# A change to a kernel

A Trainium2 kernel in Tile. Each change is traced through the code before it is run; then its result is given, and at the end why.

## The inputs

From the reference program:

~~~python
D_MODEL = 2048
BATCH = 1
SEQ = 512
DEPTH = 2
ROPE_THETA = 10000.0
ROPE_DIM = 64
Q_BLOCK = 128
NORM_EPS = 1e-6
NEG_INF = -1e30
DA_HEADS = 4
DA_QK_DIM = 64
DA_V_DIM = 128
DA_WIDTH = DA_HEADS * DA_V_DIM
DA_SUBLN_EPS = 1e-5
SW_HEADS = 16
SW_KV_HEADS = 2
SW_HEAD_DIM = 64
SW_WINDOW = 128
SW_WIDTH = SW_HEADS * SW_HEAD_DIM
SW_KV_WIDTH = SW_KV_HEADS * SW_HEAD_DIM
MLA_HEADS = 4
MLA_NOPE_DIM = 128
MLA_ROPE_DIM = 64
MLA_V_DIM = 128
MLA_Q_RANK = 512
MLA_KV_RANK = 512
MLA_WIDTH = MLA_HEADS * MLA_V_DIM
D_MIX = DA_WIDTH + SW_WIDTH + MLA_WIDTH
IN_SPLITS = (
    2 * DA_HEADS * DA_QK_DIM, 2 * DA_HEADS * DA_QK_DIM, DA_WIDTH, DA_WIDTH,
    SW_WIDTH, SW_KV_WIDTH, SW_KV_WIDTH, SW_WIDTH,
    MLA_Q_RANK, MLA_KV_RANK, MLA_ROPE_DIM, MLA_WIDTH,
)
D_IN = 5952
DEPTH_2 = 1
D_MIX_2 = D_MODEL
POOL_WIDTH = D_MIX_2 // 2
SSM_WIDTH = D_MIX_2 - POOL_WIDTH
POOL_WINDOWS = (2, 4, 8, 16)
N_POOL_GROUPS = len(POOL_WINDOWS)
POOL_GROUP = POOL_WIDTH // N_POOL_GROUPS
def setup_inputs(seed=0):
    out = dict(first_inputs(seed))
    for name, value in second_inputs(seed + 1).items():
        if name != "x":
            out[name + "_2"] = value
    return out
def setup_inputs(seed=0):
    import zlib
    import numpy as np
    out = dict(_drawn_inputs(seed))
    spreads = {}
    factors = {'diff_subln_w': 2.817,
     'sink_logits': 4.522,
     'mla_q_norm_w': 8.0,
     'mla_kv_norm_w': 8.0,
     'norm_gain_2': 8.0,
     'pool_scale_2': 23.295,
     'a_re_2': 64.0,
     'a_im_2': 62.968,
     'log_dt_2': 64.0,
     'b_re_2': 64.0,
     'b_im_2': 64.0,
     'c_re_2': 64.0,
     'c_im_2': 64.0,
     'final_gain_2': 7.711,
     'p_2': 8.0,
     'w_ple_2': 8.0,
     'w_ple_gate_2': 8.0}
    for name, (base, spread) in spreads.items():
        noise = np.random.default_rng([zlib.crc32(name.encode()), seed]).standard_normal(out[name].shape)
        drawn = base * np.exp(spread * noise) if base else spread * noise
        out[name] = __import__('jax').numpy.asarray(drawn.astype(out[name].dtype))
    for name, factor in factors.items():
        out[name] = (out[name] * factor).astype(out[name].dtype)
    return out
~~~

## The kernel

This version passes the check below. Parts that the changes do not touch are left out, as marked.

~~~python
import heapq
import math
from collections import deque
from contextlib import ExitStack
import concourse.bass as bass
import concourse.tile as tile
from concourse import mybir
F32 = mybir.dt.float32
F32R = mybir.dt.float32r
I32 = mybir.dt.int32
AF = mybir.ActivationFunctionType
ALU = mybir.AluOpType
# ... lines 13 to 15 left out
P = 128
S = 512
D = 2048
KT = D // P
NT = S // P
DEPTH = 2
EPS = 1e-6
# ... lines 23 to 25 left out
TWO_PI = 2.0 * math.pi
# ... lines 27 to 36 left out
def _cols():
# ... lines 38 to 50 left out
    for half in range(2):
        ch[f"bg{half}"] = r(B_G + 512 * half, 512)
# ... lines 53 to 56 left out
class K:
    def __init__(self, tc, ctx, t, out):
# ... lines 59 to 63 left out
        self.cp = pool("const", 1)
        self.wp = pool("wst", WBUFS)
        self.up = pool("u", UBUFS)
        self.sp = pool("small", 24)
        self.bp = pool("big", 1)
        self.dp = pool("scratch", 1, space=DRAM)
        self.pp = pool("pp", 4, space=PSUM)
# ... lines 71 to 73 left out
        self.urgent, self.att, self.bg, self.bg2 = deque(), deque(), [], []
        self.att_acc, self.att_gap = 0.0, 1.0
        self.now = 0
        self.sbusy = self.tbusy = False
# ... lines 78 to 84 stand in the diff
    def nm(self, s):
        self.n += 1
        return f"{s}{self.n}"
    def u(self, dt=F32, shape=None, name="u"):
        return self.up.tile(shape or [P, 512], dt, tag="u", name=self.nm(name))
    def small(self, n=1, dt=F32, name="s"):
        return self.sp.tile([P, n], dt, tag=f"s{n}", name=self.nm(name))
    def bank(self, tag, dt=F32, shape=None):
        pool = {"pp": self.pp, "t": self.pt}.get(tag, self.ps)
        return pool.tile(shape or [P, 512], dt, tag=tag, name=self.nm(tag))
    def step(self, ns):
        self.pe += ns
        while self.pe >= STEP_NS:
            self.pe -= STEP_NS
            self.tick()
    def run_urgent(self):
        while self.urgent:
            self.urgent.popleft()()
    def tick(self):
        self.now += 1
        self.run_urgent()
        if self.att:
            self.att_acc += 1
            while self.att and self.att_acc >= self.att_gap:
                self.att_acc -= self.att_gap
                self.run_urgent()
                self.att.popleft()()
        for q in (self.bg, self.bg2):
            while q and q[0][0] <= self.now:
                self.pop(q)
    def pop(self, q):
        self.run_urgent()
        if q is self.att:
# ... lines 118 to 121 left out
        if f is not None and f() is False:
# ... lines 123 to 125 left out
    def chain(self, fs, gap=1.0, delay=0.0, q=None):
        self.n += 1
        heapq.heappush(self.bg if q is None else q, (self.now + delay + gap, self.n, list(fs), gap))
    def drain(self, q):
        while q:
            self.pop(q)
        self.run_urgent()
    def drain_for(self, xs):
        while None in xs:
            self.pop(self.bg)
        self.run_urgent()
    def until(self, m):
        while m not in self.chained:
            self.pop(self.bg)
        self.run_urgent()
    def att_start(self, slots, steps, delay=0):
# ... lines 142 to 144 left out
    def split(self, src, hi, lo):
        self.nc.scalar.copy(hi, src)
        self.urgent.append(lambda: self.nc.vector.tensor_tensor(out=lo, in0=src, in1=hi, op=ALU.subtract))
    def split_u(self, src, shape=None):
        hi, lo = self.u(F32R, shape, "hi"), self.u(F32R, shape, "lo")
        self.split(src, hi, lo)
        return hi, lo
    def rsqrt_list(self, out, ss, scale, eps, n):
        nc = self.nc
        st = {}
        def first():
            mk = (lambda x: self.small(n, F32, x)) if n <= 8 else (lambda x: self.u(F32, [P, n], x))
            st["v"], st["y"], st["w"] = mk("rv"), mk("ry"), mk("rw")
            v, y = st["v"], st["y"]
            out.append(y)
            nc.vector.tensor_scalar(out=v, in0=ss, scalar1=scale, scalar2=eps, op0=ALU.mult, op1=ALU.add)
            nc.vector.tensor_scalar(out=y.bitcast(I32), in0=v.bitcast(I32), scalar1=-0.5, scalar2=1597463007.0,
                                    op0=ALU.mult, op1=ALU.add)
# ... lines 163 to 167 left out
        return [first, it, it, it]
    def rsqrt(self, ss, scale, eps, n):
        out = []
# ... lines 171 to 176 stand in the diff
        a = off + i * size
        return self.t[self.t["_packsrc"][name]][a:a + size].rearrange("(p c) -> p c", p=P)
    def units(self, name):
        _, n, nk, cols = self.t["_pack"][name]
        return n * self.per(name), 512 // cols, cols
    def plan(self, name):
        self.order += [(name, i, False) for i in range(self.units(name)[0])]
    def per(self, name):
        _, _, nk, cols = self.t["_pack"][name]
        return nk // (512 // cols)
    def plan_loads(self):
        at, self.loads = [], []
        for j, (name, i, _) in enumerate(self.order):
            if i % self.per(name) == 0:
                x = len(at)
                self.loads.append((at[x - RAWBUFS] if x >= RAWBUFS else 0, name, i))
# ... lines 193 to 199 stand in the diff
            _, nk, cols = self.units(name)
            n = nk * cols
            self.nc.sync.dma_start(raw[:, :n * per], self.piece_ap(name, i // per))
            for x in range(per):
# ... lines 204 to 211 stand in the diff
        if resident:
            hi, lo = self.u(F32R, name="rh"), self.u(F32R, name="rl")
        else:
            hi = self.wp.tile([P, 512], F32R, tag="whi", name=self.nm("whi"))
            lo = self.wp.tile([P, 512], F32R, tag="wlo", name=self.nm("wlo"))
            hi, lo = hi[:, :nk * cols], lo[:, :nk * cols]
        w = self.rowscale.get(name)
        if w is not None:
            w = w[:, i:i + 1]
            nc.scalar.activation(out=hi, in_=raw, func=AF.Copy, scale=w)
        else:
            nc.scalar.copy(hi, raw)
        def low():
            if w is not None:
# ... lines 226 to 231 stand in the diff
                                     for k in range(nk)], resident))
    def ahead(self, n=AHEAD):
        while self.n_split < len(self.order) and sum(not r[3] for r in self.ready) < n:
            self.split_unit()
    def take(self, name, i):
        if not self.ready:
            self.ahead()
            self.run_urgent()
        while self.ready[0][0] != name:
            self.kept.append(self.ready.popleft())
# ... lines 242 to 244 left out
    def pieces(self, name):
        n, nk, cols = self.units(name)
        for i in range(n):
            w = self.take(name, i)
            self.ahead()
            yield i * nk, cols, w, i == n - 1
    def proj_cm(self, name, mov, ncol, evac, hook=None):
        banks = None
        for k0, cols, w, last in self.pieces(name):
            n = cols // P
            if hook is not None and k0 % 2 == 0:
                hook(k0)
            if banks is None:
                banks = [self.bank("pp") for _ in range(n)]
            for j in range(n):
                o = banks[j][:, :ncol]
                c = slice(j * P, (j + 1) * P)
                for kk, (hi, lo) in enumerate(w):
                    mh, ml = mov(k0 + kk)
                    self.mm3(o, (hi[:, c], lo[:, c]), (mh, ml), k0 + kk == 0, last and kk == len(w) - 1)
                if last:
                    evac(j, banks[j])
                self.step(len(w) * 3 * (ncol / 2.4 + 3))
    def proj_tm(self, name, stat, ms, evac, hook=None):
        banks = None
        for k0, cols, w, last in self.pieces(name):
            if hook is not None and k0 % 2 == 0:
                hook(k0)
            if banks is None:
                banks = [self.bank("pp") for _ in ms]
            for m, b in zip(ms, banks):
                for kk, x in enumerate(w):
                    self.mm3(b[:, :cols], stat(k0 + kk, m), x, k0 + kk == 0, last and kk == len(w) - 1)
                if last:
                    evac(m, b)
                self.step(len(w) * 3 * (cols / 2.4 + 3))
# ... lines 281 to 285 left out
    def bmov(self, kt, t0=0, n=S):
        return self.B[:, 0, kt, t0:t0 + n], self.B[:, 1, kt, t0:t0 + n]
    def bstat(self, kt, m):
        return self.bmov(kt, m * P, P)
    def load(self, name, shape, dt=F32):
        x = self.cp.tile(shape, dt, tag=name, name=name)
        self.nc.sync.dma_start(x, self.t[name])
        return x
    def constants(self):
        nc = self.nc
        self.ident = self.load("c_ident", [P, P])
        self.B = self.bp.tile([P, 2, KT, S], F32R, tag="B", name="B")
        self.junk = self.cp.tile([P, 512], mybir.dt.bfloat16, tag="junk", name="junk")
        self.cols = self.load("p_cols", [P, 96])
        c = self.cols
# ... lines 301 to 303 left out
        for l in range(DEPTH):
            for n in IN_CHUNKS:
                self.rowscale[f"{n}_{l}"] = c[:, 32 + 16 * l:48 + 16 * l]
# ... lines 307 to 319 stand in the diff
        dots = self.small(4)
        nc.vector.tensor_reduce(out=dots, in_=prod, op=ALU.add, axis=AX.X)
        nc.scalar.activation(out=dots, in_=dots, func=AF.Exp)
        self.neglam = self.cp.tile([P, 2], F32, tag="neglam", name="neglam")
        self.subln = self.cp.tile([P, 2], F32, tag="subln", name="subln")
        for l in range(DEPTH):
            li = 0.8 - 0.6 * math.exp(-0.3 * l)
            nc.vector.scalar_tensor_tensor(out=self.neglam[:, l:l + 1], in0=dots[:, 2 * l + 1:2 * l + 2],
                                           scalar=-li, in1=dots[:, 2 * l:2 * l + 1],
                                           op0=ALU.add, op1=ALU.subtract)
            nc.vector.tensor_scalar_mul(self.subln[:, l:l + 1], c[:, l:l + 1], 1.0 - li)
# ... lines 331 to 354 stand in the diff
                c = rest
            else:
                e = math.floor(math.log2(rest))
# ... lines 358 to 366 stand in the diff
        nc.scalar.activation(out=c, in_=r, func=AF.Sin, scale=0.5)
        nc.vector.scalar_tensor_tensor(out=c, in0=c, scalar=-2.0, in1=c, op0=ALU.mult, op1=ALU.mult)
        nc.vector.tensor_scalar_add(c, c, 1.0)
    def table(self, row):
        tb = [self.u(name="tab") for _ in range(4)]
        for c in range(4):
            self.nc.sync.dma_start(tb[c], row[:, c * 512:(c + 1) * 512].to_broadcast([P, 512]))
# ... lines 374 to 388 stand in the diff
            if c == 0:
                st["ss"] = self.small(4)
            for i in (c, c + 1):
                self.sumsq(xt[i], st["ss"][:, i:i + 1])
            if after_sq:
                after_sq(c)
# ... lines 395 to 409 stand in the diff
        return [lambda: sq(0), lambda: sq(2), rs, lambda: sc(0), lambda: sc(2)] + \
            [lambda c=c: tr(c) for c in range(4)]
    def first_norm(self, x):
# ... lines 413 to 429 stand in the diff
        nc.scalar.activation(out=g, in_=b[:, :n], func=AF.Tanh, scale=0.5)
        nc.vector.scalar_tensor_tensor(out=g, in0=g, scalar=1.0, in1=b[:, :n], op0=ALU.add, op1=ALU.mult)
        return g
    def rope_lists(self, raws, fins):
        nc = self.nc
        sws = []
        def swap():
            for raw in raws:
                sw = self.u(name="sw")
                sws.append(sw)
                for q in range(4):
                    nc.sync.dma_start(sw[32 * q:32 * q + 32, :], raw[32 * (q ^ 1):32 * (q ^ 1) + 32, :])
        def mult(j):
            nc.gpsimd.tensor_tensor(out=sws[j], in0=sws[j], in1=self.sinT, op=ALU.mult)
            nc.vector.tensor_tensor(out=raws[j], in0=raws[j], in1=self.cosT, op=ALU.mult)
        def fin(j):
            nc.vector.tensor_tensor(out=raws[j], in0=raws[j], in1=sws[j], op=ALU.add)
            fins[j](raws[j])
        out = [swap, None, None]
        for j in range(len(raws)):
            out += [lambda j=j: mult(j), lambda j=j: fin(j)]
        return out
    def to_split(self, dst, i):
        def f(x):
            dst[i] = self.split_u(x)
        return f
    def pipe(self, units):
        slots = []
# ... lines 458 to 471 left out
    def sw_unit(self, l, g, pp2, i, q, kd, v, yr):
        nc = self.nc
        scale = 64 ** -0.5
        k0 = max(i - 1, 0)
# ... lines 476 to 478 left out
        st = {}
        def scores():
            p, mx = [], self.small(4, name="mx")
# ... lines 482 to 551 left out
    def causal_pt(self, p, i, pts):
# ... lines 553 to 557 left out
        for jp in range(i // 2 + 1):
            nj = min(2, i + 1 - 2 * jp)
            src = b[:, 2 * jp * P:(2 * jp + nj) * P].rearrange("p (j t) -> p j t", j=nj)
# ... lines 561 to 574 left out
    def da_units(self, l, h, qk, va, done):
        nc = self.nc
        scale = 64 ** -0.5
# ... lines 578 to 613 left out
    def mla_units(self, h, qk, vc, done):
        nc = self.nc
        scale = 192 ** -0.5
# ... lines 617 to 620 left out
        for i in range(NT):
            n = (i + 1) * P
            st = {}
            def scores(i=i, st=st):
                qn, qr, kn, kr = qk()
                st["sm"] = self.small(1, name="sm")
                b = st["b"] = self.bank(f"s{e}")
                self.causal_scores(b, i, [(qn, kn), ([x[r] for x in qr], [x[r] for x in kr])])
                st["mx"] = self.causal_max(b, i, scale)
            def exps(st=st, n=n):
                st["p"] = self.causal_exp(st["b"], st["mx"], n, scale, st["sm"])
# ... lines 632 to 647 left out
            units.append((scores, exps, norm, trans, av))
        return units
    def cm_norm_list(self, xs, n, eps, cols, after):
        nc = self.nc
        st = {"sq": []}
        def sq(j):
            s = self.u(name="sq")
            nc.scalar.activation(out=s, in_=xs[j], func=AF.Square)
            st["sq"].append(s)
        def ssum():
# ... lines 658 to 660 left out
            b = st["b"] = self.bank("t")
            for m in range(NT):
                for j, s in enumerate(st["sq"]):
                    nc.tensor.matmul(b[:, m:m + 1], s[:, m * P:(m + 1) * P], self.ones[:, :1],
                                     start=j == 0, stop=j == len(xs) - 1)
        def rs():
            self.tbusy = False
            r = self.rsqrt(st["b"][:, :NT], 1.0 / n, eps, NT)
            d = st["d"] = self.u(shape=[P, NT, P], name="dg")
            nc.vector.tensor_tensor(out=d, in0=self.ident[:, None, :].to_broadcast([P, NT, P]),
                                    in1=r[:, :, None].to_broadcast([P, NT, P]), op=ALU.mult)
        def spread():
            b = self.bank("t")
            nc.tensor.matmul(b, self.ones, st["d"].rearrange("p m t -> p (m t)"), start=True, stop=True)
            st["r"] = self.u(name="dr")
            nc.scalar.copy(st["r"], b)
        def fin(j):
            nc.vector.scalar_tensor_tensor(out=xs[j], in0=xs[j], scalar=cols[j], in1=st["r"],
# ... lines 679 to 685 stand in the diff
           "uqn", "uqr", "ukn", "ukv", "cg", "wo0", "wo1")
        self.plan_tail(f"wo2_{l}", f"wo3_{l}")
    def plan_tail(self, name, last):
        for i in range(0, KT, 2):
            self.order += [(name, i, False), (name, i + 1, False)]
            if i >= KT - RESIDENT:
                self.order += [(last, i - KT + RESIDENT, True), (last, i - KT + RESIDENT + 1, True)]
        self.order += [(last, i, False) for i in range(RESIDENT, KT)]
    def layer(self, l):
        nc = self.nc
        nm = lambda c: f"{c}_{l}"
        full = lambda kt: self.bmov(kt)
# ... lines 698 to 701 left out
            def f(j, b):
                if half == 0:
                    raws[j] = self.u(name="raw")
                nc.scalar.copy(raws[j][:, 256 * half:256 * half + 256], b[:, :256])
            return f
        def k_dup(x):
            ds = []
            for g in range(2):
# ... lines 710 to 712 left out
                ds.append(d)
            def f():
                for g in range(2):
                    kd[g] = self.split_u(ds[g])
            self.chain([f], 3)
        def v_trans():
            tb = self.bank("t")
            for m in range(NT):
                nc.tensor.transpose(tb[:, m * P:(m + 1) * P], raw3[2][:, m * P:(m + 1) * P], self.ident)
            tv = tb.rearrange("p (m g d) -> p m g d", g=2, d=64)
            for g in range(2):
                hi, lo = (self.u(F32R, [P, NT, 2, 64], "v") for _ in range(2))
                src = tv[:, :, g, None, :].to_broadcast([P, NT, 2, 64])
                self.split(src, hi, lo)
                v[g] = [x.rearrange("p m a d -> p m (a d)") for x in (hi, lo)]
        for half in range(2):
            mov = lambda kt: self.bmov(kt, 256 * half, 256)
            self.until(2 * half + 1)
            self.proj_cm(nm("bkvr"), mov, 256, ev_half(raw3, half))
            if half:
                self.chain([v_trans])
                self.chain(self.rope_lists([raw3[1]], [k_dup]))
            self.proj_cm(nm("bq0"), mov, 256, ev_half(raw4, half))
        self.chain(self.rope_lists(raw4 + [raw3[0]], [self.to_split(q[0], j) for j in range(4)] +
# ... lines 737 to 739 left out
            def f(j, b):
                r = self.u(name="raw")
                nc.scalar.copy(r, b)
                raws.append(r)
                if len(raws) == n:
                    self.chain(self.rope_lists(raws, [self.to_split(dst, i) for i in range(n)]), 1.3)
# ... lines 746 to 753 left out
            def f(j, b):
                dst.append(self.gate(b))
# ... lines 756 to 759 left out
            def f():
                self.chain([lambda j=j: gated(yb[4 * g + j], gs[j]) for j in range(4)] + [None] +
                           [lambda j=j: nc.sync.dma_start(ybd[4 * g + j], yb[4 * g + j]) for j in range(4)])
            return f
        for g in range(2):
            gs = hold[g] = []
            if g == 0:
# ... lines 767 to 770 left out
                self.drain(self.att)
# ... lines 772 to 781 left out
        self.drain(self.att)
        ya, ga = [None] * 4, []
        def da_done(h):
            def f(o):
                def after(j, x):
                    ya[h] = x
                self.chain(self.cm_norm_list([o], P, SUBLN_EPS, [self.subln[:, l:l + 1]], after))
# ... lines 789 to 803 left out
            def f(j, b):
                dst[j] = self.split_u(b)
# ... lines 806 to 810 left out
        self.drain(self.att)
# ... lines 812 to 814 left out
        self.drain(self.att)
# ... lines 816 to 828 left out
            def f():
                put(12 + h, yc[h])
                put_done.append(h)
# ... lines 832 to 838 left out
        def fetch(r):
            yb[r] = self.u(name="yb")
            nc.sync.dma_start(yb[r], ybd[r])
        def hook(k0):
# ... lines 843 to 845 left out
            for kt in (k0 - 4, k0 - 3):
                if kt >= 8:
                    gated(ya[kt - 8], ga[kt - 8])
                if kt >= 0:
                    put(kt, yb[kt] if kt < 8 else ya[kt - 8])
        self.att_start(self.pipe([x for h in range(4) for x in mla(h)]), 48, 2)
        self.proj_cm(nm("cg"), full, S, ev_gate(gc), hook)
        hold["cg"] = True
        for h in range(4):
            if yc[h] is not None:
                put_c(h)
        def last_heads(k0):
            if k0 == 12:
                self.drain(self.att)
                while len(put_done) < 4:
                    self.pop(self.bg)
                self.run_urgent()
        return last_heads
    def tail_rows(self, name, evac):
        w = {i: x[0] for _, i, x, _ in self.kept}
        self.kept.clear()
        for m in range(NT):
            b = self.bank("pp")
            kts = list(range(KT)) if m < NT - 1 else list(range(RESIDENT, KT)) + list(range(RESIDENT))
            for x, kt in enumerate(kts):
                if kt not in w:
                    w[kt] = self.take(name, kt)[0]
                    self.ahead(min(AHEAD, KT - 1 - kt))
                self.mm3(b, self.bstat(kt, m), w[kt], x == 0, x == KT - 1)
                if m == NT - 1 and WBUFS - AHEAD <= x < WBUFS:
                    self.ahead(x + 1 - WBUFS + AHEAD)
                if x == KT - 1:
                    evac(m, 3, b)
                self.step(3 * 216)
    def layer_out(self, l, xsrc, xdst, state):
        nc = self.nc
        o = [[None] * 4 for _ in range(NT)]
        ssc = [self.small(4, name="oss") for _ in range(NT)]
        st = {}
        xs = [[None] * 4 for _ in range(NT)]
        def ld(m):
            for c in range(4):
                xs[m][c] = self.u(name="x")
                nc.sync.dma_start(xs[m][c], xsrc[m * P:(m + 1) * P, c * 512:(c + 1) * 512])
        def evac(m, n, b):
            o[m][n] = self.u(name="o")
            nc.scalar.copy(o[m][n], b)
            if n < 3:
                self.chain([lambda: self.sumsq(o[m][n], ssc[m][:, n:n + 1])])
                if n == 2:
                    self.chain([lambda: ld(m)], 8 * m + 1)
                return
            self.sumsq(o[m][n], ssc[m][:, n:n + 1])
# ... lines 899 to 905 stand in the diff
                nc.gpsimd.tensor_tensor(out=o[m][c], in0=o[m][c], in1=xs[m][c], op=ALU.add)
            def save(c):
                for i in (c, c + 1):
                    nc.sync.dma_start(xdst[m * P:(m + 1) * P, i * 512:(i + 1) * 512], o[m][i])
            self.chain([rs] + [lambda c=c: post(c) for c in range(4)], 0.5, 0.5)
            n1 = self.norm_list(m, o[m], save)
            for f, d in zip(n1, (4.5, 6.3, 7.0, 7.8, 8.4, 9.3, 9.8, 10.3, 10.8)):
                self.chain([f], d)
        self.proj_tm(f"wo0_{l}", self.bstat, range(NT), lambda m, b: evac(m, 0, b), state)
        self.proj_tm(f"wo1_{l}", self.bstat, range(NT), lambda m, b: evac(m, 1, b))
        st["post"] = self.table(self.t["post"][l:l + 1, :])
        self.proj_tm(f"wo2_{l}", self.bstat, range(NT), lambda m, b: evac(m, 2, b))
        self.tail_rows(f"wo3_{l}", evac)
# ... lines 919 to 930 left out
    def exp_exact(self, x, out, k, t):
        nc = self.nc
        MAGIC = 12582912.0
# ... lines 934 to 938 left out
        nc.vector.tensor_scalar(out=k, in0=x, scalar1=1.0 / math.log(2.0), scalar2=MAGIC, op0=ALU.mult, op1=ALU.add)
        nc.vector.tensor_scalar_add(k, k, -MAGIC)
# ... lines 941 to 946 left out
        nc.vector.tensor_scalar(out=k.bitcast(I32), in0=k, scalar1=127.0, scalar2=8388608.0,
# ... lines 948 to 950 left out
    def ssm_params_list(self):
        nc, t = self.nc, self.t
        V, G = nc.vector, nc.gpsimd
        tmp_packs, packs = [], []
        def alloc(store, n):
            if not store or store[-1][1] + n > 16:
                store.append([self.u(shape=[P, 16, 32], name="pk"), 0])
# ... lines 958 to 962 left out
        st = {}
        def load():
            st["are"], st["aim"], st["ldt"] = mk(), mk(), mk()
            for n in ("are", "aim", "ldt"):
                nc.sync.dma_start(st[n], t["p_" + n])
            for n in ("k", "w", "dt", "mag", "ang", "mag2", "r", "sn", "cs"):
                st[n] = mk()
            sh = [P, 32, 16]
            st["b"] = [self.u(shape=sh, name="sb") for _ in range(2)]
            for x, n in zip(st["b"], ("p_bre", "p_bim")):
                nc.sync.dma_start(x, t[n])
            self.c = [self.u(shape=sh, name="sc") for _ in range(2)]
            for x, n in zip(self.c, ("p_cre", "p_cim")):
                nc.sync.dma_start(x, t[n])
            self.dsk = self.load("p_dsk", [P, 64])
            self.shift = self.load("c_shift", [P, 240])
            self.cnt = self.load("c_cnt", [P, 64])
        def dt():
            V.tensor_scalar_min(st["are"], st["are"], A_RE_MAX)
# ... lines 982 to 1046 left out
    def ssm_lists(self, ct, ud, yd, put):
        nc = self.nc
        V, G = nc.vector, nc.gpsimd
# ... lines 1050 to 1136 left out
        def load_u():
            U = T["U"] = self.u(shape=[P, 8, 64], name="U")
            src = ud[ct].rearrange("(g c) t k -> t c g k", c=16)
# ... lines 1140 to 1226 left out
    def second(self, xsrc):
        nc, t = self.nc, self.t
        V, G = nc.vector, nc.gpsimd
# ... lines 1230 to 1234 left out
            def f(j, b):
                ct = 4 * c + j
                if half == 0:
                    uT[ct] = self.u(shape=[P, 8, 64], name="uT")
                nc.scalar.copy(uT[ct][:, :, 32 * half:32 * half + 32], b[:, :256].rearrange("p (k t) -> p t k", t=8))
                if half:
                    nc.sync.dma_start(ud[ct], uT[ct])
# ... lines 1242 to 1244 left out
            def f(x):
                gl[ct] = x
            return f
        lists = [self.ssm_lists(ct, ud, yd, put_gl(ct)) for ct in range(8)]
        self.chain(self.ssm_params_list(), 3.0, q=self.bg2)
# ... lines 1250 to 1258 left out
        def ev_pi(c, pl):
            v = []
            def window(j):
# ... lines 1262 to 1271 left out
                def fin():
                    cur = st["cur"]
                    V.tensor_tensor(out=cur[:, :w], in0=cur[:, :w], in1=self.cnt[:, 16 * g:16 * g + w], op=ALU.mult)
                    V.scalar_tensor_tensor(out=cur, in0=cur, scalar=1.0 / w, in1=v[j], op0=ALU.mult, op1=ALU.subtract)
                    pl[j] = self.split_u(cur)
                return [lambda s=s: sh(s) for s in range(g + 1)] + [None, fin]
            def f(j, b):
                x = self.u(name="pv")
                nc.scalar.copy(x, b)
                v.append(x)
                self.chain(window(j))
            return f
        def ev_pg(c):
            def f(j, b):
                ya[4 * c + j] = self.gate(b)
            return f
        for c in range(2):
            pl = [None] * 4
            self.proj_cm(f"pi{c}", full, S, ev_pi(c, pl))
            self.proj_cm(f"pg{c}", full, S, ev_pg(c))
            self.drain_for(pl)
            for x in range(2):
# ... lines 1294 to 1298 left out
                self.proj_cm(f"wpool{g}", lambda kt: pl[2 * x + kt], S, ev_pool)
        gb = [None] * 8
        def ev_sg(c):
            def f(j, b):
                gb[4 * c + j] = self.gate(b)
            return f
        def put(kt, y):
            self.split(y, self.B[:, 0, kt, :], self.B[:, 1, kt, :])
        def hook(k0):
            for kt in (k0 - 4, k0 - 3):
                if 0 <= kt < 8:
                    put(kt, ya[kt])
        self.proj_cm("sg0", full, S, ev_sg(0))
        self.proj_cm("sg1", full, S, ev_sg(1), hook)
        gs = [None] * 8
        def glsplit(ct):
            while gl[ct] is None and gs[ct] is None:
                self.pop(self.bg2)
            if gs[ct] is None:
                gs[ct] = self.split_u(gl[ct])
                gl[ct] = None
        for c in range(4):
            val = [None] * 2
            def ev_glu(j, b):
# ... lines 1323 to 1327 left out
                nc.scalar.activation(out=a, in_=b, func=AF.Tanh, scale=0.5)
                x = val[j - 2]
                y = gb[2 * c + j - 2]
                def fin():
                    V.scalar_tensor_tensor(out=a, in0=a, scalar=1.0, in1=x, op0=ALU.add, op1=ALU.mult)
                    yv = y.rearrange("p (k t) -> p k t", t=8)
                    V.scalar_tensor_tensor(out=yv, in0=a.rearrange("p (t k) -> p k t", t=8), scalar=0.25, in1=yv,
                                           op0=ALU.mult, op1=ALU.mult)
                kt = 8 + 2 * c + j - 2
                self.chain([fin, lambda: put(kt, y)])
            def ghook(k0):
                if c == 0:
                    for ct in range(k0, min(k0 + 2, 8)):
                        glsplit(ct)
# ... lines 1342 to 1351 stand in the diff
                def tr(c):
                    self.transpose_to_B(m, c, h[m][c])
# ... lines 1354 to 1380 stand in the diff
        def ev_ple(n):
            def f(m, b):
                ple[m][n] = self.u(name="ple")
                nc.scalar.copy(ple[m][n], b)
            return f
        ssc = [self.small(4, name="fss") for _ in range(NT)]
        st = {}
        def ev_gate(m, n, b):
            a = self.u(name="pg")
            nc.scalar.activation(out=a, in_=b, func=AF.Tanh, scale=0.5)
            def f():
                V.scalar_tensor_tensor(out=a, in0=a, scalar=1.0, in1=ple[m][n], op0=ALU.add, op1=ALU.mult)
                V.scalar_tensor_tensor(out=h[m][n], in0=a, scalar=0.5, in1=h[m][n], op0=ALU.mult, op1=ALU.add)
            def g():
                self.sumsq(h[m][n], ssc[m][:, n:n + 1])
# ... lines 1396 to 1402 stand in the diff
                nc.sync.dma_start(self.out[m * P:(m + 1) * P, c * 512:(c + 1) * 512], h[m][c])
            self.chain([f, g], 0.7)
            if n == 3:
                self.chain([rs] + [lambda c=c: out(c) for c in range(4)], 0.5, 1.5)
        self.drain_for(pT)
        self.proj_tm("ple0", pstat, range(NT), ev_ple(0))
        self.proj_tm("ple1", pstat, range(NT), ev_ple(1))
        self.until(3)
        self.proj_tm("plg_0", self.bstat, range(NT), lambda m, b: ev_gate(m, 0, b))
        self.proj_tm("plg_1", self.bstat, range(NT), lambda m, b: ev_gate(m, 1, b))
        self.drain(self.bg)
        self.proj_tm("ple2", pstat, range(NT), ev_ple(2))
        self.proj_tm("ple3", pstat, range(NT), ev_ple(3))
        self.proj_tm("plg_2", self.bstat, range(NT), lambda m, b: ev_gate(m, 2, b))
        self.drain(self.bg)
        st["g"] = self.table(t["fgain"])
        self.tail_rows("plg_3", ev_gate)
        self.drain(self.bg)
    def run(self, upto=99):
        t = self.t
        x1 = self.dp.tile([S, D], F32, tag="x1", name="x1")
        x2 = self.dp.tile([S, D], F32, tag="x2", name="x2")
        for l in range(DEPTH):
            self.plan_layer(l)
        self.plan_second()
# ... lines 1428 to 1434 stand in the diff
                state = self.layer(l)
                self.layer_out(l, src, dst, state)
                src = dst
                if upto == l + 1:
                    self.drain(self.bg)
# ... lines 1440 to 1442 left out
def _layout(inp):
# ... lines 1444 to 1446 left out
    class Group:
        def __init__(self, name):
            self.name, self.parts, self.off = name, [], 0
        def add(self, name, m, nk=2):
            k, c = m.shape
# ... lines 1452 to 1454 left out
            self.parts.append(a)
# ... lines 1456 to 1460 left out
    for l in range(DEPTH):
        g = Group(f"w{l}")
        for name, cols in IN_CHUNKS.items():
            g.add(f"{name}_{l}", w_in[l][:, cols])
# ... lines 1465 to 1476 left out
    for i, name in enumerate(("pi0", "pi1", "pg0", "pg1", "si0", "si1", "sg0", "sg1")):
# ... lines 1478 to 1491 left out
    st = lambda a: np.ascontiguousarray(a.reshape(32, 128, -1).transpose(1, 0, 2))
# ... lines 1493 to 1503 left out
    cols = np.zeros((P, 96), np.float32)
# ... lines 1505 to 1516 left out
    lam = np.stack([np.stack([f(inp["diff_lambda_" + n])[l] for n in ("q1", "k1", "q2", "k2")]) for l in range(2)])
# ... lines 1518 to 1549 left out
~~~

## The check

Each version is built for the chip and then run in the instruction-level simulator with its race detector on. The run must end, and the outputs must be finite and agree with the reference within bounds. A version can fail by a data race, a semaphore race, a deadlock, NaN or inf, wrong values, a read of memory that it has not written, or a refusal by the build. The simulator fills memory that was never written with NaN and refuses most reads of bytes that still belong to an earlier tile. Tile gives a tile its slot at its first write; tiles of one tag take their slots in the order in which the code first writes them, while other ready work may be reordered; a deadlock over slots is found when the kernel is built.

## Change 1, to the kernel above

~~~diff
--- before.py
+++ after.py
@@ -78,7 +78,7 @@
         self.pe = 0.0
         self.ready = deque()
         self.order = []
-        self.n_split = 0
+        self.n_split = self.n_low = 0
         self.where = {}
         self.kept = []
         self.chained = set()
@@ -171,6 +171,17 @@
         for f in self.rsqrt_list(out, ss, scale, eps, n):
             f()
         return out[0]
+    def rsqrt1(self, ss, scale, eps):
+        V = self.nc.vector
+        v, y, w = (self.small(1, F32, x) for x in ("rv", "ry", "rw"))
+        V.tensor_scalar(out=v, in0=ss, scalar1=scale, scalar2=eps, op0=ALU.mult, op1=ALU.add)
+        V.tensor_scalar(out=y.bitcast(I32), in0=v.bitcast(I32), scalar1=-0.5, scalar2=1597463007.0,
+                        op0=ALU.mult, op1=ALU.add)
+        for c in (-3.0, -12.0, -768.0):
+            V.scalar_tensor_tensor(out=w, in0=y, scalar=v, in1=y, op0=ALU.mult, op1=ALU.mult)
+            V.scalar_tensor_tensor(out=y, in0=w, scalar=c, in1=y, op0=ALU.add, op1=ALU.mult)
+        V.tensor_scalar_mul(y, y, -1.0 / 8192.0)
+        return y
     def piece_ap(self, name, i):
         off, _, nk, cols = self.t["_pack"][name]
         size = P * nk * cols
@@ -193,7 +204,7 @@
                 at.append(j + self.per(name))
         self.loads = deque(self.loads)
     def prefetch(self):
-        while self.loads and self.loads[0][0] <= self.n_split:
+        while self.loads and self.loads[0][0] <= self.n_low:
             _, name, i = self.loads.popleft()
             per = self.per(name)
             raw = self.wp.tile([P, 1024], F32, tag="raw", name=self.nm("wraw"), bufs=RAWBUFS)
@@ -204,8 +215,9 @@
                 self.where[name, i + x] = raw[:, n * x:n * x + n]
     def split_unit(self):
         nc = self.nc
-        self.prefetch()
         name, i, resident = self.order[self.n_split]
+        if (name, i) not in self.where:
+            self.run_urgent()
         self.n_split += 1
         raw = self.where.pop((name, i))
         _, nk, cols = self.units(name)
@@ -226,6 +238,7 @@
                 nc.vector.scalar_tensor_tensor(out=lo, in0=raw, scalar=w, in1=hi, op0=ALU.mult, op1=ALU.subtract)
             else:
                 nc.vector.tensor_tensor(out=lo, in0=raw, in1=hi, op=ALU.subtract)
+            self.n_low += 1
             self.prefetch()
         self.urgent.append(low)
         self.ready.append((name, i, [(hi[:, k * cols:(k + 1) * cols], lo[:, k * cols:(k + 1) * cols])
@@ -307,13 +320,18 @@
         for n in ("pi", "pg", "si", "sg"):
             for i in range(2):
                 self.rowscale[f"{n}{i}"] = c[:, 64:80]
-    def constants2(self):
-        nc, t, c = self.nc, self.t, self.cols
+    def constants2_load(self):
+        nc, t = self.nc, self.t
         self.masks = self.load("c_mask", [P, 256])
         self.sinks = self.load("p_sinks", [P, 32])
         self.ones = self.load("c_ones", [P, P])
-        lam = self.u(name="lam")
-        nc.sync.dma_start(lam, t["p_lam"])
+        self.lam = self.u(name="lam")
+        nc.sync.dma_start(self.lam, t["p_lam"])
+        self.invf = self.load("c_invf", [P, 2])
+        self.pos = self.u(I32)
+        nc.sync.dma_start(self.pos, t["positions"].to_broadcast([P, S]))
+    def constants2(self):
+        nc, c, lam = self.nc, self.cols, self.lam
         prod = self.u(shape=[P, 4, 64], name="lamp")
         lv = lam.rearrange("p (l b a d) -> p (l b) a d", b=2, a=2, d=64)
         nc.vector.tensor_tensor(out=prod, in0=lv[:, :, 0, :], in1=lv[:, :, 1, :], op=ALU.mult)
@@ -331,24 +349,26 @@
         self.poolh = self.cp.tile([P, 8], F32, tag="poolh", name="poolh")
         nc.vector.tensor_scalar_mul(self.poolh, c[:, 18:26], 0.5)
         self.sk = [self.sinks[:, 16 * l:16 * l + 16].rearrange("p (g a j) -> p g a j", g=2, a=2) for l in range(2)]
-    def rope_tables(self):
-        nc = self.nc
-        invf = self.load("c_invf", [P, 2])
-        pos = self.u(I32)
-        nc.sync.dma_start(pos, self.t["positions"].to_broadcast([P, S]))
-        posf, k, r = self.u(), self.u(), self.u()
-        self.sinT = self.cp.tile([P, S], F32, tag="sinT", name="sinT")
-        self.cosT = self.cp.tile([P, S], F32, tag="cosT", name="cosT")
-        nc.vector.tensor_copy(posf, pos)
-        nc.vector.tensor_scalar_mul(posf, posf, invf[:, 0:1])
-        self.reduce_angle(posf, k, r)
-        self.sincos(r, self.sinT, self.cosT)
-        nc.vector.tensor_scalar_mul(self.sinT, self.sinT, invf[:, 1:2])
-    def reduce_angle(self, a, k, r):
-        nc = self.nc
+    def rope_tables_list(self):
+        nc, invf, pos = self.nc, self.invf, self.pos
+        st = {}
+        def first():
+            st["a"], st["k"], st["r"] = self.u(), self.u(), self.u()
+            self.sinT = self.cp.tile([P, S], F32, tag="sinT", name="sinT")
+            self.cosT = self.cp.tile([P, S], F32, tag="cosT", name="cosT")
+            nc.vector.tensor_copy(st["a"], pos)
+            nc.vector.tensor_scalar_mul(st["a"], st["a"], invf[:, 0:1])
+        def last():
+            self.sincos(st["r"], self.sinT, self.cosT)
+            nc.vector.tensor_scalar_mul(self.sinT, self.sinT, invf[:, 1:2])
+        return [first] + self.reduce_list(lambda: (st["a"], st["k"], st["r"])) + [None, last]
+    def reduce_list(self, tiles):
+        return [lambda x=x: self.reduce_angle(*tiles(), part=x) for x in range(4)]
+    def reduce_angle(self, a, k, r, part=None):
+        V = self.nc.vector
         MAGIC = 12582912.0
-        nc.vector.tensor_scalar(out=k, in0=a, scalar1=1.0 / TWO_PI, scalar2=MAGIC, op0=ALU.mult, op1=ALU.add)
-        nc.vector.tensor_scalar_add(k, k, -MAGIC)
+        ops = [lambda: V.tensor_scalar(out=k, in0=a, scalar1=1.0 / TWO_PI, scalar2=MAGIC, op0=ALU.mult, op1=ALU.add),
+               lambda: V.tensor_scalar_add(k, k, -MAGIC)]
         rest, src = TWO_PI, a
         for bits in (5, 6, 7, 7, 7, None):
             if bits is None:
@@ -358,9 +378,14 @@
                 q = 2.0 ** (e - bits)
                 c = math.floor(rest / q) * q
                 rest -= c
-            nc.vector.scalar_tensor_tensor(out=r, in0=k, scalar=-c, in1=src, op0=ALU.mult, op1=ALU.add)
+            ops.append(lambda c=c, src=src: V.scalar_tensor_tensor(out=r, in0=k, scalar=-c, in1=src,
+                                                                   op0=ALU.mult, op1=ALU.add))
             src = r
-        nc.vector.tensor_scalar(out=r, in0=r, scalar1=3.1415925, scalar2=-3.1415925, op0=ALU.min, op1=ALU.max)
+        ops.append(lambda: V.tensor_scalar(out=r, in0=r, scalar1=3.1415925, scalar2=-3.1415925,
+                                           op0=ALU.min, op1=ALU.max))
+        for x, f in enumerate(ops):
+            if part is None or part == min(x // 2, 3):
+                f()
     def sincos(self, r, s, c):
         nc = self.nc
         nc.scalar.activation(out=s, in_=r, func=AF.Sin)
@@ -374,15 +399,15 @@
         return tb
     def sumsq(self, src, ssc):
         self.nc.scalar.activation(out=self.junk, in_=src, func=AF.Square, accum_out=ssc)
-    def transpose_to_B(self, m, c, src):
-        nc = self.nc
-        b = self.bank("t")
+    def transpose_to_B(self, m, c, src, tag="t"):
+        nc = self.nc
+        b = self.bank(tag)
         for j in range(4):
             nc.tensor.transpose(b[:, j * P:(j + 1) * P], src[:, j * P:(j + 1) * P], self.ident)
         v = b.rearrange("p (k t) -> p k t", k=4)
         self.split(v, self.B[:, 0, 4 * c:4 * c + 4, m * P:(m + 1) * P],
                    self.B[:, 1, 4 * c:4 * c + 4, m * P:(m + 1) * P])
-    def norm_list(self, m, xt, after_sq=None):
+    def norm_list(self, m, xt, after_sq=None, tags="tttt", act=False):
         nc = self.nc
         st = {}
         def sq(c):
@@ -395,15 +420,18 @@
         def rs():
             tot = self.small(1)
             nc.vector.tensor_reduce(out=tot, in_=st["ss"], op=ALU.add, axis=AX.X)
-            st["r"] = self.rsqrt(tot, 1.0 / D, EPS, 1)
+            st["r"] = self.rsqrt1(tot, 1.0 / D, EPS)
             st["h"] = [None] * 4
         def sc(c):
             for i in (c, c + 1):
                 h = self.u(name="h")
-                nc.vector.tensor_scalar_mul(h, xt[i], st["r"])
+                if act:
+                    nc.scalar.activation(out=h, in_=xt[i], func=AF.Copy, scale=st["r"])
+                else:
+                    nc.vector.tensor_scalar_mul(h, xt[i], st["r"])
                 st["h"][i] = h
         def tr(c):
-            self.transpose_to_B(m, c, st["h"][c])
+            self.transpose_to_B(m, c, st["h"][c], tags[c])
             if c == 3:
                 self.chained.add(m)
         self.chained.discard(m)
@@ -413,17 +441,23 @@
         chains = []
         for m in range(NT):
             xt = [self.u(name="x") for _ in range(4)]
+            if m == 2:
+                self.prefetch()
             for c in range(4):
                 self.nc.sync.dma_start(xt[c], x[m * P:(m + 1) * P, c * 512:(c + 1) * 512])
-            chains.append(self.norm_list(m, xt))
+            tags = (("pp",) * 4, ("s0", "s1", "t", "t"), "tttt", "tttt")[m]
+            chains.append(self.norm_list(m, xt, tags=tags, act=m == 0))
             if m == 0:
                 self.constants()
-        for m in range(2):
-            for f in chains[m]:
-                f()
+        self.constants2_load()
+        a, b = chains[:2]
+        for f in a[:2] + b[:2] + a[2:3] + b[2:3] + a[3:5] + a[5:7] + b[3:5] + a[7:9] + b[5:9]:
+            f()
+            if f in a[7:9] + b[5:9]:
                 self.run_urgent()
+        self.run_urgent()
         for m in range(2, NT):
-            self.chain(chains[m], 1.2, 11 * (m - 2))
+            self.chain(chains[m], 1.2, 11 * (m - 2) + 1)
     def gate(self, b, n=S, out=None):
         nc = self.nc
         g = out if out is not None else self.u(name="g")[:, :n]
@@ -679,7 +713,7 @@
                                            op0=ALU.mult, op1=ALU.mult)
             after(j, xs[j])
         out = [lambda j=j: sq(j) for j in range(len(xs))]
-        return out + [ssum, None, rs, None, spread] + [lambda j=j: fin(j) for j in range(len(xs))]
+        return out + [ssum, None, rs, None, None, spread] + [lambda j=j: fin(j) for j in range(len(xs))]
     def plan_layer(self, l):
         pl = lambda *names: [self.plan(f"{n}_{l}") for n in names]
         pl("bkvr", "bq0", "bkvr", "bq0", "bq1", "bg0", "bg1", "aqk0", "av", "aqk1", "cq", "ckv", "ag",
@@ -899,7 +933,7 @@
             def rs():
                 tot = self.small(1)
                 nc.vector.tensor_reduce(out=tot, in_=ssc[m], op=ALU.add, axis=AX.X)
-                st[m] = self.rsqrt(tot, 1.0 / D, EPS, 1)
+                st[m] = self.rsqrt1(tot, 1.0 / D, EPS)
             def post(c):
                 nc.vector.scalar_tensor_tensor(out=o[m][c], in0=o[m][c], scalar=st[m], in1=st["post"][c],
                                                op0=ALU.mult, op1=ALU.mult)
@@ -1342,10 +1376,12 @@
                     self.run_urgent()
             self.proj_cm(f"glu{c}", lambda kt: gs[kt], S, ev_glu, ghook)
         h = [[None] * 4 for _ in range(NT)]
+        def fetch(n):
+            for m in range(NT):
+                h[m][n] = self.u(name="h")
+                nc.sync.dma_start(h[m][n], xsrc[m * P:(m + 1) * P, n * 512:(n + 1) * 512])
         def evac(m, n, b):
-            x = self.u(name="h")
-            nc.sync.dma_start(x, xsrc[m * P:(m + 1) * P, n * 512:(n + 1) * 512])
-            h[m][n] = x
+            x = h[m][n]
             V.tensor_tensor(out=x, in0=x, in1=b, op=ALU.add)
             if n == 3:
                 self.chained.discard(m)
@@ -1354,27 +1390,30 @@
                     if c == 3:
                         self.chained.add(m)
                 self.chain([lambda c=c: tr(c) for c in range(4)], 0.6, 0.5)
-        def whook(k0):
-            if k0 == 12:
-                self.drain(self.bg)
+        def whook(n):
+            def f(k0):
+                if k0 == 10:
+                    fetch(n)
+                if k0 == 12 and n == 0:
+                    self.drain(self.bg)
+            return f
         pT = [None] * 2
+        xs = []
+        def ptr_load():
+            for i in range(2):
+                x = self.u(shape=[P, 2, 2 * P], name="pin")
+                nc.sync.dma_start(x, t["p"][2 * i * P:2 * i * P + 2 * P, :].rearrange("(m p) c -> p m c", p=P))
+                xs.append(x)
         def ptr(kt):
-            xs = []
-            def ld():
-                for m in range(NT):
-                    x = self.u(shape=[P, P], name="pin")
-                    nc.sync.dma_start(x, t["p"][m * P:(m + 1) * P, kt * P:(kt + 1) * P])
-                    xs.append(x)
-            def f():
-                b = self.bank("t")
-                for m in range(NT):
-                    nc.tensor.transpose(b[:, m * P:(m + 1) * P], xs[m], self.ident)
-                pT[kt] = self.split_u(b)
-            return [ld, None, None, f]
-        self.proj_tm("wx_0", self.bstat, range(NT), lambda m, b: evac(m, 0, b), whook)
-        self.proj_tm("wx_1", self.bstat, range(NT), lambda m, b: evac(m, 1, b))
-        self.chain(ptr(0) + ptr(1), 2, 4)
-        self.proj_tm("wx_2", self.bstat, range(NT), lambda m, b: evac(m, 2, b))
+            b = self.bank("t")
+            for m in range(NT):
+                nc.tensor.transpose(b[:, m * P:(m + 1) * P], xs[m // 2][:, m % 2, kt * P:(kt + 1) * P], self.ident)
+            pT[kt] = self.split_u(b)
+        self.proj_tm("wx_0", self.bstat, range(NT), lambda m, b: evac(m, 0, b), whook(0))
+        self.proj_tm("wx_1", self.bstat, range(NT), lambda m, b: evac(m, 1, b), whook(1))
+        self.chain([ptr_load, None, None, lambda: ptr(0), lambda: ptr(1)], 3, 2)
+        self.proj_tm("wx_2", self.bstat, range(NT), lambda m, b: evac(m, 2, b), whook(2))
+        fetch(3)
         self.tail_rows("wx_3", evac)
         pstat = lambda kt, m: [x[:, m * P:(m + 1) * P] for x in pT[kt]]
         ple = [[None] * 4 for _ in range(NT)]
@@ -1396,7 +1435,7 @@
             def rs():
                 tot = self.small(1)
                 V.tensor_reduce(out=tot, in_=ssc[m], op=ALU.add, axis=AX.X)
-                st[m] = self.rsqrt(tot, 1.0 / D, EPS, 1)
+                st[m] = self.rsqrt1(tot, 1.0 / D, EPS)
             def out(c):
                 V.scalar_tensor_tensor(out=h[m][c], in0=h[m][c], scalar=st[m], in1=st["g"][c],
                                        op0=ALU.mult, op1=ALU.mult)
@@ -1428,7 +1467,7 @@
         self.plan_loads()
         with self.tc.manual_schedule():
             self.first_norm(t["x"])
-            self.chain([self.constants2, self.rope_tables], 3)
+            self.chain([self.constants2] + self.rope_tables_list(), 1.5, 4)
             src = t["x"]
             for l in range(DEPTH):
                 dst = (x1, x2)[l]
~~~

### Trace

1. Hunks in order.
- `n_low` is added to `__init__`.
- `rsqrt1` is new, with three `s1` small tiles.
- `prefetch` is gated on `n_low`. `split_unit` drops its leading prefetch and calls `run_urgent` when the raw is missing. `low` increments `n_low`.
- `constants2` is split into loads and compute. `lam` and `pos` (tag `u`) are written earlier.
- `rope_tables` becomes a list of steps, and `reduce_angle` takes `part`.
- `transpose_to_B` and `norm_list` take PSUM tags, and `norm_list` takes `act`.
- `first_norm` gets an explicit interleave and an early prefetch.
- `cm_norm_list` gains one `None`.
- `layer_out` and the final norm use `rsqrt1`.
- In `second`, `h` is fetched early per `n`, and `p` is loaded as two tiles.
- `run` chains the table steps.

2. `rsqrt1` algebra. Let u = v·y² for the current true estimate; a Newton step is -(u-3)·y/2.
- Trip 1: w = u, and (u-3)·y equals -2y'.
- Trip 2: y holds -2y', so w = 4u. With c = -12, 4(u-3)·(-2y') = -8(u-3)y' = 16y''.
- Trip 3: w = 256u. With c = -768, 256(u-3)·16y'' = 4096·(-2y''') = -8192y'''.

The last line multiplies by `-1.0 / 8192.0`, which gives y'''. The constants and sign are right. `scalar=v` is a [P,1] operand, legal for the Vector engine. `v`, `y` and `w` are each written before being read, the first write of `y` going through the bitcast. Three tiles of `s1` fit within 24 slots, and callers keep only the returned `y`.

3. Prefetch gating: can `self.where.pop((name, i))` miss? `plan_loads` gives load x the threshold 0 for x < RAWBUFS, otherwise `at[x - RAWBUFS]`. The value `at[k]` is the order index just past the units of load k. The first call sits in `first_norm` at `m == 2`, after `plan_loads` and before any `split_unit`; with `n_low` = 0 it issues exactly the threshold-0 loads.

For a later unit j whose raw is missing, `run_urgent` empties the deque. Every `low` appended so far then runs, so `n_low` = `n_split` = j. The threshold is the end of an earlier load's units, hence at most j. Each `low` calls `self.prefetch()`, and the loads leave in FIFO order, so the entry exists. This relies on a load's units being adjacent in `order`: `plan_tail` emits i and i+1 together, which holds for a two-unit load.

A raw slot is now reused only after the `low` that reads it has been traced. The slot-order risk therefore falls.

4. `first_norm` order. `a` and `b` each hold nine functions: sq, sq, rs, sc, sc, tr0 to tr3. The order is a0 a1 b0 b1 a2 b2 a3 a4 a5 a6 b3 b4 a7 a8 b5 to b8, and all eighteen run, each after its producer. Transposes read `self.ident`, loaded in `constants()` at m = 0.

PSUM: a's four transposes use `pp`, which has four slots. The lo subtractions of a5 and a6 stay queued until after a7, and at that point three `pp` tiles are live, so no fourth slot has to be freed first. Then b uses s0, s1, t, t, with `run_urgent` after each, so each bank's reader is traced before the next transpose. The tags resolve through `bank`: `s0` and `s1` go to `self.ps`, the tags that `mla_units` uses too. The pool's slot count is left out, but one slot per tag suffices.

The `act` path gives ScalarE an ACTIVATE Copy with a [P,1] scale. The Trainium skill's page on ScalarE allows a per-partition pointer scale, and the tile comes from `rsqrt1` on VectorE, so Tile places that wait.

5. `u` slots at the start: 16 x tiles, `lam`, `pos` and up to 8 h tiles, 26 at most against `UBUFS`, which is left out. x tiles of a and b free at their sc steps. The layer phase holds hi/lo pairs for q, k and v, raws, gates and residents, a comparable load. Nothing printed closes this with a number; no fault is visible.

6. Names and first writers. `constants2` uses `nc, c, lam`; `self.cols` is set in `constants`. The printed body, lines 320 to 330 plus the diff, uses no `t`. `rope_tables_list()` is evaluated in `run` after `first_norm`, so `self.invf` and `self.pos` exist. In `reduce_angle` there are 2 + 6 + 1 = 9 operations. `min(x // 2, 3)` gives parts 0,0,1,1,2,2,3,3,3, all run in order. The lambdas bind `c` and `src`, so no late binding occurs. A call without `part` still runs everything, as the SSM code may do.

7. Are sinT and cosT written before `mult` reads them? The table chain starts at time 5.5 with gap 1.5 and eight entries, so `last` is at 16. Row block 3 starts at 13.2 with gap 1.2, and its last transpose is at 22.8. The layer calls `self.until(3)` before the second `bkvr` pass, popping the heap until that transpose has run. Only after that pass is a rope list chained. `last` lies earlier in the heap, so it is traced first. The repush time inside `pop` is left out, but with either the old time or the present time as base the tables stay ahead. Masks and sinks are loaded before any attention unit is started.

8. `second`. `proj_tm` calls the hook for even k0. With 512 columns `units` returns nk = 1, so k0 runs 0 to 15 and both 10 and 12 occur. `whook(0)` to `whook(2)` fetch n = 0 to 2, and `fetch(3)` precedes `tail_rows`. Each `evac(m, n, b)` therefore finds `h[m][n]` already written by DMA. The drain stays at k0 = 12 for n = 0. The x2 rows were saved in chains run before B was rebuilt, and x2 is a Tile DRAM tile whose dependence is tracked.

Could the early fetch block the drain over slots? The drained steps are `fin` and `put`, which allocate no `u` tile and issue no sync DMA. In the tail the live set is 16 h, 2 pin, 4 pT and the residents, against `layer_out` with 16 o, x tiles, 4 table tiles and residents. The new peak is smaller.

9. The p load: rows 256i to 256i+255 go as "(m p) c -> p m c" into [P,2,256], 512 fp32 per partition, exactly a `u` slot. Block m reads `xs[m // 2][:, m % 2, ...]`: m = 3 takes tile 1, half 1, rows 384 to 511. The partition dimension stays dim 0 on the SBUF side. `ptr_load` precedes `ptr(0)` in one chain, and `drain_for(pT)` forces both before `pstat`.

10. The added `None` in `cm_norm_list` only delays `spread`, which takes its own `t` bank; `st["d"]` lives one step longer.

11. Weighing. No printed line yields a wrong value, an unwritten read or a slot cycle. The riskiest new access is the gated raw lookup, closed by `self.run_urgent()` with `self.n_low += 1` ahead of `self.prefetch()`. Residual doubt lies in `UBUFS` and the unseen `pop` body. The forecast is a pass.

Verdict before the run: it passes the check (chance of passing: 86 in 100).

### Result

The version passed the check.

## Why change 1 passed

A near version deadlocked:

~~~text
DeadlockException: Deadlock detected!
Tile wraw4728_23826 (needed by I-23827, InstDMACopy from kernel.py::213) is waiting for a slot of tag 'raw' of pool 'wst' (bufs=3); all of that tag's slots are held by wraw4710_23760, wraw4715_23774, wraw4720_23801.
If the tiles on a line above must be live at the same time, raise bufs= for their tag or give some of them another tag.
  line 1586, in kernel: _build(nc, arrays, pack, packsrc, out)
  line 1578, in _build: with tile.TileContext(nc) as tc, ExitStack() as ctx:
~~~

From that version to this one (the hunks that bear on the fault; one other is left out):

~~~diff
--- before.py
+++ after.py
@@ -79,5 +79,5 @@
         self.ready = deque()
         self.order = []
-        self.n_split = 0
+        self.n_split = self.n_low = 0
         self.where = {}
         self.kept = []
@@ -205,5 +205,5 @@
         self.loads = deque(self.loads)
     def prefetch(self):
-        while self.loads and self.loads[0][0] <= self.n_split:
+        while self.loads and self.loads[0][0] <= self.n_low:
             _, name, i = self.loads.popleft()
             per = self.per(name)
@@ -216,6 +216,7 @@
     def split_unit(self):
         nc = self.nc
-        self.prefetch()
         name, i, resident = self.order[self.n_split]
+        if (name, i) not in self.where:
+            self.run_urgent()
         self.n_split += 1
         raw = self.where.pop((name, i))
@@ -238,4 +239,5 @@
             else:
                 nc.vector.tensor_tensor(out=lo, in0=raw, in1=hi, op=ALU.subtract)
+            self.n_low += 1
             self.prefetch()
         self.urgent.append(low)
~~~

The easiest break is reuse of the three `raw` slots, as in the near version's message: `wraw4728_23826`, needed by a DMA, waits while `wraw4710_23760`, `wraw4715_23774` and `wraw4720_23801` hold all of `bufs=3`.

There `split_unit` began with `self.prefetch()`, gated by `self.loads[0][0] <= self.n_split`. `n_split` counts a unit when its split is traced, but the unit's last raw reader, `low`, is only queued by `self.urgent.append(low)`. When `ahead()` splits consecutive units, nothing between them runs that queue. A raw DMA could thus be traced ahead of the `low` that frees its slot. That a later instruction in the written order then closed the cycle is likely; the message names the slots, not the pair.

Here the gate is `n_low`, raised inside `low` just before its own `self.prefetch()`, so a load is traced only after the readers of the slot it reuses. If a raw is missing, `self.run_urgent()` traces the pending `low`s first.

The code and the message decide this. The kernel before the change had the early prefetch and passed; probably `tick` emptied `urgent` in time there, but no printed line shows it. The deadlocked build gave no program, so nothing reached a chip.

The trace in hindsight. The forecast was right. Step 3 decided it: it saw that `low` now precedes the reuse of its raw slot and that `run_urgent` makes the missing raw appear, the point where the near version failed. It did not say how the old gate fails.

The recounted numbers hold: the 8192 factor, nine operations in `reduce_angle`, 16 against 22.8 in step 7, rows 384 to 511 in step 9. Steps 5 and 8 leaned on the unprinted `UBUFS`, step 7 on the unprinted body of `pop`. Step 7's claim that the tables stay ahead with the present time as base is not shown: `until` pops at a fixed `now`, where the gap of 1.2 would sort ahead of the gap of 1.5 if both chains were then pending. The pass settles both doubts for this build and simulator run, and nothing about the chip.

To carry over. When a change moves or gates prefetch into a small ring of slots, check that the gate counts the traced last readers of the old tile, not the start of work whose last read is deferred in a queue.
